# A change to a kernel

A Trainium2 kernel in raw Bass. Each change is traced through the code before it is run; then its result is given, and at the end why.

## The inputs

From the reference program:

~~~python
D_MODEL = 2048
BATCH = 1
SEQ = 256
DEPTH = 1
D_MIX = D_MODEL
C_CONV = D_MIX // 2
HEAD_DIM = 64
N_HEADS = (D_MIX - C_CONV) // HEAD_DIM
N_KV = 2
GROUP = N_HEADS // N_KV
ATTN_W = N_HEADS * HEAD_DIM
KV_W = N_KV * HEAD_DIM
CONV_WIDTH = 31
WINDOW = 128
BLOCK = 128
LN_EPS = 1e-5
NEG_INF = -1e30
DEEPNORM_ALPHA = (2 * DEPTH) ** 0.25
DEEPNORM_BETA = (8 * DEPTH) ** -0.25
SPLIT_SIZES = (C_CONV, C_CONV, C_CONV, ATTN_W, KV_W, KV_W, ATTN_W)
D_IN = sum(SPLIT_SIZES)
SPLIT_POINTS = tuple(int(p) for p in np.cumsum(SPLIT_SIZES)[:-1])
MEM_LEN = 256
EPS = 1e-6
NEG = -1e30
BIG = 1e30
NSA_HEADS = 8
NSA_KV_HEADS = 2
NSA_GROUP = NSA_HEADS // NSA_KV_HEADS
NSA_DK = 128
NSA_DV = 128
CMP_LEN = 32
CMP_STRIDE = 16
CMP_HIDDEN = 256
SEL_BLOCK = 64
SEL_TOP = 16
WINDOW_2 = 512
NSA_QBLOCK = 64
GLA_HEADS = 4
GLA_DK = 128
GLA_DV = 256
GLA_GATE_RANK = 16
GLA_GATE_NORM = 16.0
GLA_CHUNK = 64
D_MIX_2 = NSA_HEADS * NSA_DV + GLA_HEADS * GLA_DV
MEM_HEADS = 4
MEM_DH = 128
def setup_inputs(seed=0):
    out = dict(first_inputs(seed))
    for name, value in second_inputs(seed + 1).items():
        if name != "x":
            out[name + "_2"] = value
    return out
def setup_inputs(seed=0):
    import zlib
    import numpy as np
    out = dict(_drawn_inputs(seed))
    spreads = {}
    factors = {'b_in': 7.48,
     'conv_b': 6.968,
     'conv_ln_g': 2.712,
     'conv_ln_b': 8.0,
     'sinks': 8.0,
     'g_q_2': 2.92,
     'g_kc_2': 7.798,
     'g_ks_2': 5.559,
     'g_kw_2': 5.297,
     'b_gk_2': 3.714,
     'g_gla_out_2': 3.132,
     'g_cross_2': 8.0,
     'g_mem_2': 8.0,
     'g_cq_2': 8.0,
     'g_ck_2': 8.0,
     'g_ffn_2': 8.0}
    for name, (base, spread) in spreads.items():
        noise = np.random.default_rng([zlib.crc32(name.encode()), seed]).standard_normal(out[name].shape)
        drawn = base * np.exp(spread * noise) if base else spread * noise
        out[name] = jnp.asarray(drawn.astype(out[name].dtype))
    for name, factor in factors.items():
        out[name] = (out[name] * factor).astype(out[name].dtype)
    return out
~~~

## The kernel

This version passes the check below. Parts that the changes do not touch are left out, as marked.

~~~python
from contextlib import ExitStack
import concourse.bass as bass
from concourse import mybir
P = 128
ALU = mybir.AluOpType
ACT = mybir.ActivationFunctionType
F32 = mybir.dt.float32
F32R = mybir.dt.float32r
I32 = mybir.dt.int32
U8 = mybir.dt.uint8
AX_X = mybir.AxisListType.X
T = 256
TT = T // P
D = 2048
KT = D // P
NG = 512
STEP = 2
CHUNK = 4
LEAD = 3
NSLOT = 4
NRAW = 4
C = 1024
TAPS = 31
HEADS = 16
HD = 64
KVH = 2
ALPHA = 2.0 ** 0.25
LN_EPS = 1e-5
NEG = -1e30
EPS = 1e-6
QH = 8
DK = 128
NCMP = (T - 32) // 16 + 1
CMP_LEN = 32
GH = 4
DV = 256
MH = 4
# ... lines 38 to 42 left out
def stack_kernel(nc, a, out):
# ... lines 44 to 67 left out
    for part, (g0, n) in enumerate(PARTS):
# ... lines 69 to 77 left out
    G = {g["name"]: g for g in groups}
# ... lines 79 to 92 left out
    chunk_of_step = {}
# ... lines 94 to 96 left out
    n_steps = at_step
    step_cols = [g["n"] for g in groups for _ in range(g["ns"])]
    with ExitStack() as ctx:
        def sem(name):
            return ctx.enter_context(nc.semaphore(name))
# ... lines 102 to 104 left out
        ctx.enter_context(nc.sbuf_tensor("fence", [P, (nc.sbuf_usable_end - BASE) // 4 - 16], F32))
# ... lines 106 to 109 left out
        hi = put("hi", 32, [P, NSLOT, STEP * NG], F32R)
        lo = put("lo", 48, [P, NSLOT, STEP * NG], F32R)
        x = put("x", 64, [P, TT, D])
        aH = put("aH", 80, [P, KT, T], F32R)
        aL = put("aL", 96, [P, KT, T], F32R)
# ... lines 115 to 123 left out
        ident = const("ident", [P, P])
        ones = const("ones", [P, T])
        NCOL = 101
        cols = const("cols", [P, 229])
# ... lines 128 to 138 left out
        mv = const("mv", [P, TT, 2])
        assert small[0] <= nc.sbuf_usable_end - BASE, (small[0], nc.sbuf_usable_end - BASE)
        ps_g = [[ctx.enter_context(nc.psum_tensor(f"ps_g{p}{t}", [P, NG], F32)) for t in range(TT)]
                for p in range(2)]
        ps_m = [ctx.enter_context(nc.psum_tensor(f"ps_m{i}", [P, NG], F32)) for i in range(4)]
        s_raw = [sem(f"raw_landed{i}") for i in range(NRAW)]
        s_hi = sem("hi_ready")
        s_lo = sem("lo_ready")
        s_used = sem("steps_multiplied")
        s_direct = sem("direct_chunks_multiplied")
        s_free = [sem(f"pair{p}_evacuated") for p in range(2)]
# ... lines 150 to 152 left out
        s_pool = sem("constants_made")
# ... lines 154 to 161 left out
        def plus_steps(later):
            return 0 if later is None else later[0] * later[1]
        def wait_raw(e, chunk, later=None):
            turns = 0 if later is None else plus(later, 16 * later[1] // (CHUNK // STEP * NRAW))
            e.wait_ge(s_raw[chunk % NRAW], 16 * (chunk // NRAW + 1) + turns)
        def step_view(buf, s):
            n = step_cols[s]
            return buf[:, s % NSLOT, :STEP * n]
        def raw_view(s):
            c, n = chunk_of_step[s], step_cols[s]
            half = (s - chunks[c]["step"]) * STEP * n
            return raw[:, c % NRAW, half:half + STEP * n]
        def pair_of(g):
            return g["i"] % 2
        def evacuated(e, g, later=None):
            e.wait_ge(s_free[pair_of(g)], TT * (g["i"] // 2 + 1) + plus(later, TT))
        def psum_ready(e, g, later=None):
            e.wait_ge(s_used, g["s0"] + g["ns"] + plus_steps(later))
# ... lines 180 to 187 left out
        UNITS_GU = NG // P // 2
        def build_bank(name, u):
            return ps_m[u if name.startswith("gu") else (builds[name][0] + u) % 4]
        def build_pe(pe, name, src, before=None, only=None, later=None):
# ... lines 192 to 205 left out
        def build_act(act, name, dst, gain=None, before=None, only=None, later=None, offset=None):
# ... lines 207 to 223 left out
        def build_dve(dve, name, dst_hi, dst_lo, gain=None, only=None, later=None):
# ... lines 225 to 241 left out
        def A(buf, k0=0):
            return lambda k, n: buf[:, k0 + k:k0 + k + n, :]
        def A_at(buf, k0):
            return lambda k, n: buf[:, bass.ds(k0 + k, n), :]
        def gemm(pe, g, j, opH, opL, before=None, later=None):
# ... lines 247 to 267 left out
        def split_hi(act, s, later=None):
            if s >= n_steps:
                return
            wait_raw(act, chunk_of_step[s], later)
# ... lines 272 to 283 stand in the diff
        def bias_slot(e, name):
            i = bias_groups.index(name)
            e.wait_ge(s_bias[i % 2], 16 * (i // 2 + 1))
            return bias[:, i % 2, :G[name]["n"]]
        q_sb = put("q_sb", 112, [P, TT, C])
        qT = put("qT", 120, [P, 8, T])
        c_h = put("c_h", 128, [P, TT, C])
        gT = put("gT", 128, [P, 8, T])
        hT = put("hT", 136, [P, 8, T + TAPS - 1])
        cT = put("cT", 145.25, [P, 8, T])
        stg = put("stg", 153.25, [P, TT, NG])
        h_lin = put("h_lin", 153.25, [P, NG])
        kT = put("kT", 157.25, [P, KVH, T])
        v_sb = put("v_sb", 159.25, [P, TT, P])
        sS = put("sS", 160.25, [P, 2, 3 * P])
        pT = put("pT", 163.25, [P, 2, 3 * P])
        k_dup = put("k_dup", 163.25, [P, TT, KVH, 2, HD])
# ... lines 301 to 304 left out
        mean_sb = put("mean_sb", 166.75, [P, T])
        rstd_sb = put("rstd_sb", 144, [P, T])
# ... lines 307 to 312 left out
        CB, CLG, CLB, GM, GC, GME, GF, BGK, GQ, GKC, GKS, GKW, GCQ, GCK = (
# ... lines 314 to 323 left out
        s_stga = sem("staged_through_act")
        s_ch = sem("conv_input_ready")
        s_cht = sem("conv_input_transposed")
        s_pad = sem("conv_input_padded")
        s_hT = sem("conv_input_T_ready")
        s_conv = sem("conv_taps")
# ... lines 330 to 339 left out
        s_gat = sem("gate_transposed")
        s_gT = sem("gate_T_ready")
        s_lns = sem("conv_ln_sums")
        s_lnc = sem("conv_ln_steps")
# ... lines 344 to 350 left out
        yn = put("yn", 112, [P, TT, QH, DK])
# ... lines 352 to 372 left out
        nq = put("nq", 181.75, [P, TT, QH, DK])
# ... lines 374 to 384 left out
        gates = const("gates", [P, TT, 24])
# ... lines 386 to 409 left out
        ckn = put("ckn", 197.75, [P, TT, MH, DK])
        cvn = put("cvn", 201.75, [P, TT, MH * DK])
        cqn = put("cqn", 112, [P, TT, MH, DK])
        scr4 = put("scr4", 116, [P, TT, MH, DK])
# ... lines 414 to 420 left out
        guH = put("guH", 112, [P, 24, T], F32R)
        guL = put("guL", 136, [P, 24, T], F32R)
# ... lines 423 to 425 left out
        ss_m, ss_x2, ss_x3, colcq = st3[:, 0:2], st3[:, 2:4], st3[:, 4:6], st3[:, 6:7]
        ss_ck, ss_cq = st3[:, 8:16], st3[:, 16:24]
# ... lines 428 to 436 left out
        s_sqs = sem("squares_scratch")
        s_ffs = sem("ffn_scale_ready")
        sq_f = put("sq_f", 136, [P, D])
        s_var = sem("variances")
        s_sqrt = sem("square_roots")
# ... lines 442 to 453 left out
        s_cpv = sem("cmp_pv")
        s_cyn = sem("cmp_normalized")
        s_gsig = sem("gates_ready")
# ... lines 457 to 472 left out
        s_y2g = sem("gla_rows_ready")
# ... lines 474 to 479 stand in the diff
        def _(sp):
# ... lines 481 to 552 left out
        def _(pool):
            k = [0]
            def own(ins):
                k[0] += 1
                ins.then_inc(s_pool, 1)
                pool.wait_ge(s_pool, k[0])
            own(pool.memset(ident[:], 0.0))
# ... lines 560 to 566 stand in the diff
                own(pool.affine_select(out=mask1[:, P:], in_=mask1[:, P:], compare_op=ALU.is_gt, fill=NEG, base=0,
                                       pattern=[[1, 2 * P]], channel_multiplier=-1))
                own(pool.affine_select(out=mask1[:, P:], in_=mask1[:, P:], compare_op=ALU.is_ge, fill=NEG, base=P,
                                       pattern=[[-1, 2 * P]], channel_multiplier=1))
            def layer_two_constants():
# ... lines 572 to 589 left out
                                       pattern=[[P, TT]], channel_multiplier=1))
# ... lines 591 to 623 stand in the diff
        gla_units = {2: (4, 5), 3: (6,), 4: (7,)}
        @block.tensor
        def _(pe):
# ... lines 627 to 696 left out
            def attn_slot(i):
                if i in score_slot:
                    scores(score_slot[i])
                if i - 3 in score_slot:
                    probs_T(score_slot[i - 3])
# ... lines 702 to 709 stand in the diff
                    pe.wait_ge(s_gT, c)
                for t in range(TT):
                    last = pe.transpose(ps_m[1][:, t * P:(t + 1) * P],
                                        stg[:, t, (c % 4) * P:(c % 4 + 1) * P], ident[:])
# ... lines 714 to 724 stand in the diff
                    gemm(pe, g, j, A(aH), A(aL),
# ... lines 726 to 738 left out
# ... lines 739 to 752 stand in the diff
# ... lines 753 to 1107 left out
        def _(act):
# ... lines 1109 to 1134 left out
            def probs_copy(u):
                act.wait_ge(s_pt, u + 1)
                if u >= 2:
                    act.wait_ge(s_pv, u - 1)
                act.copy(pT[:, u % 2, :], ps_m[2][:, 0:3 * P]).then_inc(s_pTc, 1)
            def gate_copy(c):
                act.wait_ge(s_gat, c + 1)
                act.copy(gT[:, c, :], ps_m[1][:, 0:T]).then_inc(s_gT, 1)
            def attn_slot(i):
                if i - 1 in score_slot:
                    exps(score_slot[i - 1])
                if i - 4 in score_slot:
                    probs_copy(score_slot[i - 4])
            for g in groups[:11]:
                for j in range(g["ns"]):
# ... lines 1150 to 1166 left out
                        k_T()
# ... lines 1168 to 1198 stand in the diff
            for g in groups[11:15]:
# ... lines 1200 to 1436 left out
            for part, (g0, n) in enumerate(PARTS):
# ... lines 1438 to 1443 left out
                turn = NRAW * CHUNK // STEP
# ... lines 1445 to 1450 left out
        def _(dve):
            def link(ins):
# ... lines 1453 to 1459 stand in the diff
                last = dve.tensor_tensor(cols[:, dst:dst + 16], cols[:, src:src + 16], cols[:, GM:GM + 16], ALU.mult)
# ... lines 1461 to 1475 left out
            def evac(g, dst):
                psum_ready(dve, g)
                b = bias_slot(dve, g["name"])
                for t in range(TT):
                    dve.tensor_tensor(dst(t), ps_g[pair_of(g)][t][:, :g["n"]], b, ALU.add
                                      ).then_inc(s_free[pair_of(g)], 1)
            def evac_stage(i, name):
                g = G[name]
                psum_ready(dve, g)
                b = bias_slot(dve, name)
                if i == 3:
                    dve.wait_ge(s_gat, 4)
                if i == 4:
                    dve.wait_ge(s_gat, 8)
                for t in range(TT):
                    dve.tensor_tensor(stg[:, t, :], ps_g[pair_of(g)][t][:], b, ALU.add).then_inc(s_free[pair_of(g)], 1)
            def glu(j):
                dve.wait_ge(s_stga, j + 1)
                dve.tensor_tensor(c_h[:, :, j * NG:(j + 1) * NG], c_h[:, :, j * NG:(j + 1) * NG], stg[:],
                                  ALU.mult).then_inc(s_ch, 1)
            conv_order = [(half, k, c) for half in range(2) for k in range(TAPS) for c in range(4)]
            conv_at = [0]
            def conv(n):
                for half, k, c in conv_order[conv_at[0]:conv_at[0] + n]:
# ... lines 1500 to 1505 left out
                    src = hT[:, ct, k:k + T]
                    w = convw[:, ct, k:k + 1]
                    if k == 0:
                        dve.tensor_scalar(cT[:, ct, :], src, w, cols[:, CB + ct:CB + ct + 1], ALU.mult,
                                          ALU.add).then_inc(s_conv, 1)
                    else:
                        dve.wait_ge(s_conv, i - 3)
# ... lines 1513 to 1518 stand in the diff
                link(dve.scalar_tensor_tensor(out=sS[:, u % 2, :], in0=ps_m[0][:, 0:3 * P], scalar=HD ** -0.5,
# ... lines 1520 to 1524 left out
            def normalize(u):
                dve.wait_ge(s_pv, u + 1)
                link(dve.tensor_tensor(den[:, u, :], den[:, u, :], esk[:, u, :], ALU.add))
                link(dve.reciprocal(rden[:, u, :], den[:, u, :]))
                o = (u % 2) * 2 * HD
                for t in range(TT):
                    last = dve.tensor_scalar(q_sb[:, t, u * HD:(u + 1) * HD],
                                             ps_m[3][:, o + t * HD:o + (t + 1) * HD], rden[:, u, t:t + 1], None,
                                             ALU.mult)
                last.then_inc(s_yn, 1)
            def gate_attn(j):
                dve.wait_ge(s_stga, 5 + j)
                dve.wait_ge(s_yn, 8 * (j + 1))
                dve.tensor_tensor(q_sb[:, :, j * NG:(j + 1) * NG], q_sb[:, :, j * NG:(j + 1) * NG], stg[:],
                                  ALU.mult).then_inc(s_yat, 1)
# ... lines 1540 to 1551 stand in the diff
                    dve.wait_ge(s_lnc, LNC_READ_SUMS + 1)
                    dve.tensor_tensor(cT[:], cT[:], rstd_sb[:].unsqueeze(1).to_broadcast([P, 8, T]),
# ... lines 1554 to 1612 stand in the diff
            build_dve(dve, "yattn", A(aH, 8), A(aL, 8))
# ... lines 1614 to 1625 stand in the diff
                                      ).then_inc(s_free[pair_of(g)], 1)
# ... lines 1627 to 1639 left out
            def variance(ap, n, eps=EPS):
                dve.tensor_scalar(ap, ap, 1.0 / n, eps, ALU.mult, ALU.add).then_inc(s_var, 1)
# ... lines 1642 to 1648 left out
            def layer_norm_gain(q):
                c = slice(q * NG, (q + 1) * NG)
                dve.wait_ge(s_xt, built("h", 4 * q + 4))
                for i, op in ((0, ALU.mult), (1, ALU.add)):
                    last = dve.tensor_tensor(x[:, :, c], x[:, :, c],
                                             ln_rows[:, i, c].unsqueeze(1).to_broadcast([P, TT, NG]), op)
                    if i == 0:
                        link(last)
# ... lines 1657 to 1663 stand in the diff
                                             cols[:, HG + 2 * u + k:HG + 2 * u + k + 1],
                                             cols[:, HB + 2 * u + k:HB + 2 * u + k + 1], ALU.mult, ALU.add)
                link(last)
                dve.tensor_tensor(aL[:, 2 * u:2 * u + 2, :].rearrange("p k t -> p (k t)"), h_lin[:],
# ... lines 1668 to 1675 stand in the diff
            rooted(ss)
# ... lines 1677 to 1688 left out
            def q_rows(i):
# ... lines 1690 to 1697 stand in the diff
            def kv_rows(i, name, v_):
                g = G[name]
                psum_ready(dve, g)
                for t in range(TT):
                    take(g, t, stg2[:, t, 0:T], 0, T)
                    take(g, t, v_[:, t, :], T, 2 * T).then_inc(s_free[pair_of(g)], 1)
                evacuated(dve, g)
                rows = stg2[:, :, 0:T].rearrange("p t (h d) -> p t h d", h=KVH)
# ... lines 1706 to 1720 stand in the diff
                    for kv in range(KVH):
                        last = dve.tensor_tensor(
                            kp[:, i, 16 * h:16 * h + 16, kv, :],
# ... lines 1724 to 1731 stand in the diff
            for kv in range(KVH):
# ... lines 1733 to 1735 left out
            last.then_inc(s_c2v, 1)
# ... lines 1737 to 1746 stand in the diff
                last = dve.scalar_tensor_tensor(out=pc[:, :, h, 0:NCMP], in0=distc[:, :, 0:NCMP],
# ... lines 1748 to 1751 left out
# ... lines 1752 to 1763 stand in the diff
            for t in range(TT):
                dve.scalar_tensor_tensor(out=gates[:, t, :], in0=ps_g[pair_of(g)][t][:, 0:24], scalar=r2[:, t:t + 1],
                                         in1=bgate[:], op0=ALU.mult, op1=ALU.add)
# ... lines 1767 to 1781 stand in the diff
                if u >= 2:
                    dve.wait_ge(s_pt2, u - 1)
                link(dve.scalar_tensor_tensor(out=sS2[:, u % 2, :], in0=dist2[:], scalar=2.0 ** -(h + 1),
                                              in1=ps_m[2][:, 0:3 * P], op0=ALU.mult, op1=ALU.add))
                dve.tensor_reduce(mx2[:, u, 0:1], sS2[:, u % 2, 0:P], AX_X, ALU.max, negate=True)
                dve.tensor_reduce(mx2[:, u, 1:2], sS2[:, u % 2, P:], AX_X, ALU.max, negate=True).then_inc(s_sm2, 1)
            def normalize2(u):
# ... lines 1789 to 1794 left out
                for t in range(TT):
                    last = dve.scalar_tensor_tensor(out=yn[:, t, h, :], in0=ps_m[1][:, t * DK:(t + 1) * DK],
# ... lines 1797 to 1804 stand in the diff
# ... lines 1805 to 1847 left out
            def level_take(i):
                for h in range(TT if i < 8 else 1):
                    dve.wait_ge(s_gP, 2 * i + h + 1)
                    src = ps_m[2 + h][:].rearrange("p (g q) -> p g q", g=GH)
                    if i == 8:
                        dve.tensor_copy(sT[:, 2], src).then_inc(s_gS, 1)
                    else:
                        l = LEVELS if i == 0 else LEVELS - i
# ... lines 1856 to 1861 stand in the diff
            dve.wait_ge(s_gS, 1)
# ... lines 1863 to 1872 stand in the diff
# ... lines 1873 to 1890 left out
            dve.tensor_tensor(yn[:], yn[:], ss_n.rearrange("p (t h) -> p t h", t=TT).unsqueeze(3).to_broadcast(
# ... lines 1892 to 1903 stand in the diff
                          lambda k: cols[:, GNS:GNS + 1] if k < 8 else cols[:, GGL + k % 2:GGL + k % 2 + 1], only=us)
# ... lines 1905 to 1908 left out
# ... lines 1909 to 1915 stand in the diff
                psum_ready(dve, g, later)
                for t in range(TT):
                    c = x[:, t, bass.ds(j * NG + plus(later, 2 * NG), NG)]
# ... lines 1919 to 1939 stand in the diff
                    dve.tensor_scalar(dst[:, t].rearrange("p h d -> p (h d)"), ps_g[pair_of(g)][t][:], scale[:, t:t + 1],
                                      None, ALU.mult).then_inc(s_free[pair_of(g)], 1)
# ... lines 1942 to 1957 stand in the diff
                                  ALU.mult).then_inc(s_free[pair_of(g)], 1)
            for u in range(MH):
# ... lines 1960 to 1964 left out
# ... lines 1965 to 1981 stand in the diff
                if hidden is not None:
                    dve.wait_ge(s_xt, built(f"gu{hidden}", 4) + plus(later, UNITS_GU))
# ... lines 1984 to 1989 left out
            for part, (g0, n) in enumerate(PARTS):
                gate_up(g0)
# ... lines 1992 to 2000 stand in the diff
# ... lines 2001 to 2017 left out
~~~

## The check

Each version is built for the chip and then run in the instruction-level simulator with its race detector on. The run must end, and the outputs must be finite and agree with the reference within bounds. A version can fail by a data race, a semaphore race, a deadlock, NaN or inf, wrong values, a read of memory that it has not written, or a refusal by the build. The simulator fills memory that was never written with NaN and refuses most reads of bytes that still belong to an earlier tile.

## Change 1, to the kernel above

~~~diff
--- before.py
+++ after.py
@@ -272,12 +272,14 @@
             if s >= NSLOT:
                 act.wait_ge(s_used, s - NSLOT + 1 + plus_steps(later))
             act.copy(step_view(hi, s), raw_view(s)).then_inc(s_hi, 1)
-        def split_lo(pool, s, later=None):
-            pool.wait_ge(s_hi, s + 1 + plus_steps(later))
+        def split_lo(dve, s, later=None):
+            if s >= n_steps:
+                return
+            dve.wait_ge(s_hi, s + 1 + plus_steps(later))
             if s >= NSLOT:
-                pool.wait_ge(s_used, s - NSLOT + 1 + plus_steps(later))
-            pool.tensor_tensor(step_view(lo, s), raw_view(s), step_view(hi, s).bitcast(F32),
-                               ALU.subtract).then_inc(s_lo, 1)
+                dve.wait_ge(s_used, s - NSLOT + 1 + plus_steps(later))
+            dve.tensor_tensor(step_view(lo, s), raw_view(s), step_view(hi, s).bitcast(F32),
+                              ALU.subtract).then_inc(s_lo, 1)
         bias_groups = ["cv0", "cg0", "cv1", "cg1", "q0", "q1", "kv", "ga0", "ga1", "ag0", "ag1",
                        "wo0", "wo1", "wo2", "wo3"]
         bias_used = sem("output_bias_added")
@@ -474,6 +476,7 @@
         s_rl = sem("gla_gate_ready")
         s_mem = sem("mem_landed")
         conv_units = 8 * TAPS
+        LNI = 20
         LNC_READ_SUMS = 3
         n_dve = [0]
         @block.sync
@@ -560,7 +563,7 @@
             own(pool.affine_select(out=ident[:], in_=ident[:], compare_op=ALU.not_equal, fill=1.0, base=0,
                                    pattern=[[-1, P]], channel_multiplier=1))
             def window_mask():
-                pool.memset(ones[:], 1.0)
+                own(pool.memset(ones[:], 1.0))
                 own(pool.memset(mask1[:], 0.0))
                 own(pool.affine_select(out=mask1[:, 0:P], in_=mask1[:, 0:P], compare_op=ALU.is_ge, fill=NEG, base=0,
                                        pattern=[[-1, P]], channel_multiplier=1))
@@ -591,33 +594,11 @@
                 own(pool.memset(tri[:], 1.0))
                 own(pool.affine_select(out=tri[:], in_=tri[:], compare_op=ALU.is_gt, fill=0.0, base=0,
                                        pattern=[[1, P]], channel_multiplier=-1))
-            turn = NRAW * CHUNK // STEP
-            s = 0
-            while s < n_steps:
-                run = 1
-                while (s + run < n_steps and step_cols[s + run] == step_cols[s] and
-                       chunk_of_step[s + run] - chunk_of_step[s + run - 1] <= 1):
-                    run += 1
-                if s == G["kv"]["s0"]:
-                    window_mask()
-                if s == G["nwin"]["s0"]:
-                    layer_two_constants()
-                peeled = turn if s < NSLOT else 0
-                for i in range(peeled):
-                    split_lo(pool, s + i)
-                if s == 0:
-                    pool.memset(hT[:, :, 0:TAPS - 1], 0.0).then_inc(s_pad, 1)
-                n = (run - peeled) // turn
-                if n > 1:
-                    with pool.Fori(0, n) as it:
-                        for i in range(turn):
-                            split_lo(pool, s + peeled + i, (it, turn))
-                else:
-                    n = 0
-                for i in range(peeled + n * turn, run):
-                    split_lo(pool, s + i)
-                s += run
-        POOL_CONSTS = 18
+            pool.memset(hT[:, :, 0:TAPS - 1], 0.0).then_inc(s_pad, 1)
+            window_mask()
+            layer_two_constants()
+        WINDOW_CONSTS = 7
+        POOL_CONSTS = 19
         ga = G["ga0"]["s0"]
         nsa_units = {3 + 2 * u if u < 7 else 10 + u: u for u in range(2 * QH)}
         score_slot = {2 + 7 * u // 4: u for u in range(HEADS)}
@@ -702,8 +683,6 @@
                 if i - 5 in score_slot:
                     pv(score_slot[i - 5])
             def gate_T(c):
-                if c == 0:
-                    pe.wait_ge(s_lnc, LNC_READ_SUMS)
                 if c % 4 == 0:
                     pe.wait_ge(s_stga, 3 + c // 4)
                 if c >= 1:
@@ -714,11 +693,12 @@
                 last.then_inc(s_gat, 1)
             def channel_sum(i, src):
                 if i == 0:
+                    pe.wait_ge(s_pool, WINDOW_CONSTS)
                     pe.wait_ge(s_conv, conv_units)
                 else:
                     pe.wait_ge(s_lna, 1)
                 for c in range(8):
-                    last = pe.matmul(ps_m[1][:, 0:T], ones[:, 0:P], src[:, c, :], start=(c == 0), stop=(c == 7))
+                    last = pe.matmul(ps_m[1][:, T:2 * T], ones[:, 0:P], src[:, c, :], start=(c == 0), stop=(c == 7))
                 last.then_inc(s_lns, 1)
             for g in groups[:11]:
                 for j in range(g["ns"]):
@@ -739,14 +719,14 @@
                     if g["name"] == "ga0" and j == 1:
                         k_T()
                     i = g["s0"] + j - ga
-                    if i == 7:
+                    if i == LNI:
                         channel_sum(0, cT)
-                    if i == 11:
+                    if i == LNI + 3:
                         channel_sum(1, sq_sb)
-                    if 15 <= i < 19:
-                        gate_T(i - 15)
-                    if 22 <= i < 26:
-                        gate_T(4 + i - 22)
+                    if 10 <= i < 14:
+                        gate_T(i - 10)
+                    if 18 <= i < 22:
+                        gate_T(4 + i - 18)
                     if i >= 2:
                         attn_slot(i)
             def before_y(u):
@@ -1168,31 +1148,31 @@
                     i = g["s0"] + j - ga
                     if i >= 3:
                         attn_slot(i)
-                    if i == 9:
+                    if i == LNI + 2:
                         act.wait_ge(s_lnc, 2)
                         act.wait_ge(s_conv, conv_units)
                         act.activation(sq_sb[:], cT[:], ACT.Square).then_inc(s_lna, 1)
-                    if i == 12:
+                    if i == LNI + 4:
                         act.wait_ge(s_lnc, LNC_READ_SUMS)
                         act.activation(rstd_sb[:], rstd_sb[:], ACT.Sqrt).then_inc(s_lna, 1)
-                    if i == 14:
+                    if i == 9:
                         sigmoid(2, ACT.Silu)
-                    if 16 <= i < 20:
-                        gate_copy(i - 16)
-                    if i == 16:
+                    if 11 <= i < 15:
+                        gate_copy(i - 11)
+                    if i == LNI + 6:
                         act.wait_ge(s_lnc, LNC_READ_SUMS + 2)
                         for c in range(8):
                             last = act.activation(cT[:, c, :], cT[:, c, :], ACT.Silu,
                                                   scale=cols[:, CLG + c:CLG + c + 1],
                                                   bias=cols[:, CLB + c:CLB + c + 1])
                         last.then_inc(s_lna, 1)
-                    if i == 21:
+                    if i == 17:
                         sigmoid(3, ACT.Silu)
-                    if 23 <= i < 27:
-                        gate_copy(4 + i - 23)
-                    if i == 29:
+                    if 19 <= i < 23:
+                        gate_copy(4 + i - 19)
+                    if i == 25:
                         sigmoid(4, ACT.Silu)
-                    if i == 28:
+                    if i == LNI + 8:
                         act.wait_ge(s_lnc, LNC_READ_SUMS + 3)
                         act.copy(ycH[:], cT[:]).then_inc(s_ych, 1)
                     i = g["s0"] + j - ga
@@ -1453,7 +1433,19 @@
                 n_dve[0] += 1
                 ins.then_inc(s_dve, 1)
                 dve.wait_ge(s_dve, n_dve[0])
-            build_dve(dve, "x", A(aH), A(aL))
+            split_to = [0]
+            def keep_up(p):
+                for q in range(split_to[0], p + LEAD + 1):
+                    split_lo(dve, q)
+                    split_to[0] = q + 1
+            for u in range(3):
+                build_dve(dve, "x", A(aH), A(aL), only=[u])
+                keep_up(u - LEAD)
+            build_dve(dve, "x", A(aH), A(aL), only=[3])
+            for u in range(4, 8):
+                keep_up(u - 4)
+                build_dve(dve, "x", A(aH), A(aL), only=[u])
+            keep_up(7)
             dve.wait_ge(s_cols, 1)
             link(dve.tensor_copy(cols[:, 0:197], ps_m[2][:, 0:197]))
             for dst, src in ((HG, LNG), (HB, LNB)):
@@ -1513,6 +1505,8 @@
                         dve.scalar_tensor_tensor(out=cT[:, ct, :], in0=src, scalar=w, in1=cT[:, ct, :],
                                                  op0=ALU.mult, op1=ALU.add).then_inc(s_conv, 1)
             def softmax(u):
+                if u == 0:
+                    dve.wait_ge(s_pool, WINDOW_CONSTS)
                 dve.wait_ge(s_sc, u + 1)
                 if u >= 2:
                     dve.wait_ge(s_pt, u - 1)
@@ -1540,12 +1534,12 @@
             def layer_norm_sum(i):
                 dve.wait_ge(s_lns, i + 1)
                 if i == 0:
-                    dve.tensor_scalar(mean_sb[:], ps_m[1][:, 0:T], 1.0 / C, None, ALU.mult).then_inc(s_lnc, 1)
+                    dve.tensor_scalar(mean_sb[:], ps_m[1][:, T:2 * T], 1.0 / C, None, ALU.mult).then_inc(s_lnc, 1)
                     dve.wait_ge(s_lnc, 1)
                     dve.tensor_tensor(cT[:], cT[:], mean_sb[:].unsqueeze(1).to_broadcast([P, 8, T]),
                                       ALU.subtract).then_inc(s_lnc, 1)
                 else:
-                    dve.tensor_scalar(rstd_sb[:], ps_m[1][:, 0:T], 1.0 / C, LN_EPS, ALU.mult,
+                    dve.tensor_scalar(rstd_sb[:], ps_m[1][:, T:2 * T], 1.0 / C, LN_EPS, ALU.mult,
                                       ALU.add).then_inc(s_lnc, 1)
                     dve.wait_ge(s_lna, 2)
                     dve.reciprocal(rstd_sb[:], rstd_sb[:]).then_inc(s_lnc, 1)
@@ -1554,59 +1548,73 @@
                                       ALU.mult).then_inc(s_lnc, 1)
             def half(j):
                 return lambda t: c_h[:, t, j * NG:(j + 1) * NG]
-            evac(G["cv0"], half(0))
-            evac_stage(0, "cg0")
-            glu(0)
-            conv(40)
-            evac(G["cv1"], half(1))
-            conv(40)
-            dve.wait_ge(s_ch, 1)
-            evac_stage(1, "cg1")
-            glu(1)
-            conv(44)
-            evac(G["q0"], lambda t: q_sb[:, t, 0:NG])
-            conv(45)
-            evac(G["q1"], lambda t: q_sb[:, t, NG:])
-            conv(40)
-            g = G["kv"]
-            psum_ready(dve, g)
-            b = bias_slot(dve, "kv")
-            for t in range(TT):
-                src = ps_g[pair_of(g)][t]
-                for d in range(2):
-                    dve.tensor_tensor(k_dup[:, t, :, d, :], src[:, 0:P].rearrange("p (k d) -> p k d", k=KVH),
-                                      b[:, 0:P].rearrange("p (k d) -> p k d", k=KVH), ALU.add)
-                dve.tensor_tensor(v_sb[:, t, :], src[:, P:2 * P], b[:, P:2 * P], ALU.add
-                                  ).then_inc(s_free[pair_of(g)], 1)
-            for i in range(2, 36):
+            def conv_share(p):
+                if p >= 20:
+                    conv(min(4 + p % 2, conv_units - conv_at[0]))
+            def kv_evac():
+                g = G["kv"]
+                psum_ready(dve, g)
+                b = bias_slot(dve, "kv")
+                for t in range(TT):
+                    src = ps_g[pair_of(g)][t]
+                    for d in range(2):
+                        dve.tensor_tensor(k_dup[:, t, :, d, :], src[:, 0:P].rearrange("p (k d) -> p k d", k=KVH),
+                                          b[:, 0:P].rearrange("p (k d) -> p k d", k=KVH), ALU.add)
+                    dve.tensor_tensor(v_sb[:, t, :], src[:, P:2 * P], b[:, P:2 * P], ALU.add
+                                      ).then_inc(s_free[pair_of(g)], 1)
+            for p in range(8, G["wo0"]["s0"]):
+                keep_up(p)
+                if p == 8:
+                    evac(G["cv0"], half(0))
+                if p == 16:
+                    evac_stage(0, "cg0")
+                if p == 17:
+                    glu(0)
+                if p == 24:
+                    evac(G["cv1"], half(1))
+                if p == 32:
+                    dve.wait_ge(s_ch, 1)
+                    evac_stage(1, "cg1")
+                if p == 33:
+                    glu(1)
+                if p == 40:
+                    evac(G["q0"], lambda t: q_sb[:, t, 0:NG])
+                if p == 48:
+                    evac(G["q1"], lambda t: q_sb[:, t, NG:])
+                if p == 56:
+                    kv_evac()
+                i = p - ga
                 if i - 6 in score_slot:
                     normalize(score_slot[i - 6])
                 if i in score_slot:
                     softmax(score_slot[i])
-                if i < 7:
-                    conv(min(8, conv_units - conv_at[0]))
-                if i == 7:
-                    dve.wait_ge(s_conv, conv_units)
                 if i == 8:
-                    layer_norm_sum(0)
                     dve.wait_ge(s_ch, 2)
                     evac_stage(2, "ga0")
-                if i == 12:
+                if i == 16:
+                    evac_stage(3, "ga1")
+                if i == LNI:
+                    conv(conv_units - conv_at[0])
+                if i == LNI + 1:
+                    layer_norm_sum(0)
+                if i == LNI + 4:
                     layer_norm_sum(1)
-                if i == 19:
-                    evac_stage(3, "ga1")
-                if i == 26:
+                if i == 24:
+                    evac_stage(4, "ag0")
+                if i == LNI + 7:
                     dve.wait_ge(s_gT, 8)
                     dve.wait_ge(s_lna, 3)
                     dve.tensor_tensor(cT[:], cT[:], gT[:], ALU.mult).then_inc(s_lnc, 1)
-                if i == 27:
-                    evac_stage(4, "ag0")
-                if i == 30:
-                    gate_attn(0)
-                if i == 29:
+                if i == LNI + 9:
                     dve.wait_ge(s_ych, 1)
                     dve.tensor_tensor(ycL[:], cT[:], ycH[:].bitcast(F32), ALU.subtract).then_inc(s_ycl, 1)
+                conv_share(p)
+            for i in range(32, 36):
+                keep_up(ga + i)
+                if i - 6 in score_slot:
+                    normalize(score_slot[i - 6])
                 if i == 32:
+                    gate_attn(0)
                     dve.wait_ge(s_yat, 1)
                     evac_stage(5, "ag1")
             gate_attn(1)
@@ -1614,12 +1622,14 @@
             for j in range(4):
                 g = G[f"wo{j}"]
                 c = slice(j * NG, (j + 1) * NG)
+                keep_up(g["s0"] + 4)
                 b = bias_slot(dve, g["name"])
                 for t in range(TT):
                     last = dve.scalar_tensor_tensor(out=x[:, t, c], in0=x[:, t, c], scalar=ALPHA, in1=b,
                                                     op0=ALU.mult, op1=ALU.add)
                 last.then_inc(bias_used, 1)
                 dve.wait_ge(bias_used, j + 1)
+                keep_up(g["s0"] + 7)
                 psum_ready(dve, g)
                 for t in range(TT):
                     dve.tensor_tensor(x[:, t, c], x[:, t, c], ps_g[pair_of(g)][t][:], ALU.add
@@ -1657,7 +1667,10 @@
                 last.then_inc(s_x1, 1)
             dve.wait_ge(s_xn, 4)
             u0 = builds["h"][0]
+            nq0 = G["nq0"]["s0"]
             for u in range(8):
+                if u >= 4:
+                    keep_up(nq0 + u - 4)
                 dve.wait_ge(s_xh, u0 + u + 1)
                 for k in range(2):
                     last = dve.tensor_scalar(h_lin[:, k * T:(k + 1) * T], build_bank("h", u)[:, k * T:(k + 1) * T],
@@ -1668,8 +1681,9 @@
                                   aH[:, 2 * u:2 * u + 2, :].rearrange("p k t -> p (k t)").bitcast(F32),
                                   ALU.subtract).then_inc(s_xl, 1)
                 dve.wait_ge(s_xl, u0 + u + 1)
-                if u in (3, 4, 6, 7):
-                    layer_norm_gain((3, 4, 6, 7).index(u))
+            for q in range(4):
+                keep_up(nq0 + 4 + q)
+                layer_norm_gain(q)
             link(dve.tensor_scalar(colq, cols[:, GQ:GQ + 1], float(DK) ** -0.5, None, ALU.mult))
             dve.wait_ge(s_ss, 1)
             variance(ss, D)
@@ -1690,8 +1704,11 @@
                 evac_rows(f"nq{i}", lambda t: nq[:, t, 4 * i:4 * i + 4, :].rearrange("p h d -> p (h d)"))
                 rows = nq[:, :, 4 * i:4 * i + 4, :]
                 sums = ss_q[:, i].rearrange("p (t h) -> p t h", t=TT)
+                p = G[f"nq{i}"]["s0"] + 8
+                keep_up(p + 1)
                 head_squares(rows, stg2[:].rearrange("p t (h d) -> p t h d", h=4), sums)
                 variance(ss_q[:, i], DK)
+                keep_up(p + 2)
                 rooted(ss_q[:, i])
                 dve.tensor_tensor(rows, rows, sums.unsqueeze(3).to_broadcast([P, TT, 4, DK]),
                                   ALU.mult).then_inc(s_t2s, 1)
@@ -1706,15 +1723,19 @@
                 sums = ss_k[:, i].rearrange("p (t h) -> p t h", t=TT)
                 head_squares(rows, stg2[:, :, T:2 * T].rearrange("p t (h d) -> p t h d", h=KVH), sums)
                 variance(ss_k[:, i], DK)
+                keep_up(g["s0"] + 9)
                 rooted(ss_k[:, i])
                 dve.tensor_tensor(rows, rows, sums.unsqueeze(3).to_broadcast([P, TT, KVH, DK]),
                                   ALU.mult).then_inc(s_t2s, 1)
             q_rows(0)
+            keep_up(G["ncmp"]["s0"])
             q_rows(1)
+            keep_up(G["nslc"]["s0"])
             evac_rows("ncmp", lambda t: stg2[:, t, :])
             dve.memset(hidTv[:], 0.0).then_inc(s_c2v, 1)
             dve.memset(vc_bd[:], 0.0)
             dve.memset(pc[:], 0.0).then_inc(s_t2s, 1)
+            keep_up(G["nslc"]["s0"] + 4)
             dve.wait_ge(s_t2c, 6)
             for i, (src, pe0) in enumerate(((kcT, PEK), (vcT, PEV))):
                 for h in range(2):
@@ -1724,8 +1745,11 @@
                             src[:, kv, 16 * h:16 * h + 16 * NCMP].rearrange("p (n b) -> p b n", b=16),
                             cols[:, pe0 + 16 * h:pe0 + 16 * h + 16].unsqueeze(2).to_broadcast([P, 16, NCMP]), ALU.add)
                 last.then_inc(s_kp, 1)
+            keep_up(G["nwin"]["s0"])
             kv_rows(0, "nslc", vs)
+            keep_up(G["nwin"]["s0"] + 2)
             gla_masks()
+            keep_up(G["nwin"]["s0"] + 4)
             dve.wait_ge(s_c2, 1)
             link(dve.tensor_copy(kcn[:], ps_m[1][0:2 * NCMP, 0:P]))
             dve.wait_ge(s_t2s, 3)
@@ -1737,10 +1761,13 @@
             link(dve.tensor_tensor(sq_c[:], kcn[:], kcn[:], ALU.mult))
             link(dve.tensor_reduce(ss_c, sq_c[:], AX_X, ALU.add))
             variance(ss_c, DK)
+            keep_up(G["nwin"]["s0"] + 5)
             rooted(ss_c)
             dve.tensor_scalar(kcn[:], kcn[:], ss_c, None, ALU.mult).then_inc(s_t2s, 1)
+            keep_up(G["glq0"]["s0"])
             dve.wait_ge(s_t2c, 7)
             kv_rows(1, "nwin", vw)
+            keep_up(G["glq0"]["s0"] + 3)
             dve.wait_ge(s_csc, 1)
             src = ps_m[2][:, 0:256].rearrange("p (t h n) -> p t h n", t=TT, h=QH)
             for h in range(QH):
@@ -1752,12 +1779,15 @@
             pcv = pc[:, :, :, 0:NCMP].rearrange("p t h n -> p (t h) n")
             link(dve.tensor_reduce(mxc, pcv, AX_X, ALU.max))
             dve.tensor_tensor(pcv, pcv, mxc.unsqueeze(2).to_broadcast([P, TT * QH, NCMP]), ALU.subtract).then_inc(s_csm, 1)
+            keep_up(G["glq0"]["s0"] + 5)
             dve.wait_ge(s_cexp, 1)
             link(dve.tensor_reduce(denc, pcv, AX_X, ALU.add))
             link(dve.reciprocal(rc, denc))
             link(dve.tensor_tensor(rc.rearrange("p (t h) -> p t h", t=TT), rc.rearrange("p (t h) -> p t h", t=TT),
                                    visc[:].unsqueeze(2).to_broadcast([P, TT, QH]), ALU.mult))
             dve.tensor_tensor(pcv, pcv, rc.unsqueeze(2).to_broadcast([P, TT * QH, NCMP]), ALU.mult).then_inc(s_t2s, 1)
+            lq1 = G["lq1"]["s0"]
+            keep_up(lq1)
             g = G["glq0"]
             psum_ready(dve, g)
             dve.wait_ge(s_t2c, 11)
@@ -1767,15 +1797,6 @@
                 last = take(g, t, stg2[:, t, 0:T], 24, 24 + T)
                 last.then_inc(s_free[pair_of(g)], 1)
             evacuated(dve, g)
-            for i in range(4):
-                t, kv = i // KVH, i % KVH
-                if i == 0:
-                    dve.wait_ge(s_gsig, 1)
-                dve.wait_ge(s_cpv, i + 1)
-                gt = gates[:, t, :].rearrange("p (h b) -> p h b", b=3)[:, 4 * kv:4 * kv + 4, 0:1]
-                dve.tensor_tensor(yn[:, t, 4 * kv:4 * kv + 4, :], ps_m[1][:].rearrange("p (h d) -> p h d", h=4),
-                                  gt.to_broadcast([P, 4, DK]), ALU.mult).then_inc(s_cyn, 1)
-            dve.wait_ge(s_cyn, 4)
             def softmax2(u):
                 br, h = divmod(u, QH)
                 dve.wait_ge(s_sc2, u + 1)
@@ -1797,8 +1818,20 @@
                                                     scalar=rden2[:, u, t:t + 1], in1=yn[:, t, h, :], op0=ALU.mult,
                                                     op1=ALU.add)
                 last.then_inc(s_yn2, 1)
-            lq1 = G["lq1"]["s0"]
-            for i in range(3, 31):
+            for i in range(4):
+                t, kv = i // KVH, i % KVH
+                keep_up(lq1 + 1 + i)
+                if i == 0:
+                    dve.wait_ge(s_gsig, 1)
+                if i == 3:
+                    softmax2(0)
+                dve.wait_ge(s_cpv, i + 1)
+                gt = gates[:, t, :].rearrange("p (h b) -> p h b", b=3)[:, 4 * kv:4 * kv + 4, 0:1]
+                dve.tensor_tensor(yn[:, t, 4 * kv:4 * kv + 4, :], ps_m[1][:].rearrange("p (h d) -> p h d", h=4),
+                                  gt.to_broadcast([P, 4, DK]), ALU.mult).then_inc(s_cyn, 1)
+            dve.wait_ge(s_cyn, 4)
+            for i in range(4, 31):
+                keep_up(lq1 + i)
                 if i == 29:
                     dve.wait_ge(s_z, 3)
                     link(dve.scalar_tensor_tensor(out=gz[:], in0=gz[:], scalar=0.0, in1=QK[1][:], op0=ALU.min, op1=ALU.subtract))
@@ -1856,6 +1889,7 @@
                         dve.wait_ge(s_gS, 2 * i + h + 1)
                         dve.copy_predicated(sT[:, h], lmask[:, l, :].unsqueeze(1).to_broadcast([P, GH, P]), src
                                             ).then_inc(s_gS, 1)
+            keep_up(lq1 + 31)
             dve.wait_ge(s_t2c, 19)
             level_diff(1)
             dve.memset(sT[:], 0.0).then_inc(s_gS, 1)
@@ -1863,10 +1897,12 @@
             level_take(0)
             level_diff(2)
             for i in range(1, 9):
+                keep_up(lq1 + 30 + 2 * i)
                 level_operand(i)
                 if i + 2 <= 8:
                     dve.wait_ge(s_gQ, i)
                     level_diff(i + 2)
+                keep_up(lq1 + 31 + 2 * i)
                 level_take(i)
                 if i == 1:
                     evac_rows("lv0", lambda t: vl[:, t, 0:2, :].rearrange("p h v -> p (h v)"))
@@ -1892,12 +1928,14 @@
                 [P, TT, QH, DK]), ALU.mult).then_inc(s_y2n, 1)
             for i in range(4):
                 t, hp = divmod(i, 2)
+                keep_up(G["lr2"]["s0"] + 2 + i)
                 dve.wait_ge(s_go, i + 1)
                 dve.tensor_copy(yg[:, t, 2 * hp:2 * hp + 2, :].rearrange("p h v -> p (h v)"), ps_m[2 + i % 2][:]
                                 ).then_inc(s_goc, 1)
             dve.wait_ge(s_goc, 4)
             head_squares(yg[:], sc8[:], ss_g.rearrange("p (t h) -> p t h", t=TT))
             variance(ss_g, DV)
+            keep_up(G["lr2"]["s0"] + 7)
             evac_rows("lr2", lambda t: rl[:, t, 768:])
             def y2_lo(us):
                 build_dve(dve, "y2", A(aH), A(aL),
@@ -1909,7 +1947,9 @@
             dve.wait_ge(s_rl, 1)
             dve.tensor_tensor(yg[:].rearrange("p t h v -> p t (h v)"), yg[:].rearrange("p t h v -> p t (h v)"),
                               rl[:], ALU.mult).then_inc(s_y2g, 1)
-            y2_lo(range(4, 8))
+            for j in gla_units:
+                keep_up(G["w2o0"]["s0"] + j)
+                y2_lo(gla_units[j])
             def residual(name, later=None):
                 g = G[name]
                 j = int(name[-1])
@@ -1919,21 +1959,29 @@
                     dve.tensor_tensor(c, c, ps_g[pair_of(g)][t][:], ALU.add).then_inc(s_free[pair_of(g)], 1)
             def mem_units(us):
                 build_dve(dve, "mem", A(mH), A(mL), lambda k: cols[:, GME + k:GME + k + 1], only=us)
+            keep_up(G["w2o1"]["s0"])
             residual("w2o0")
+            keep_up(G["w2o2"]["s0"])
             residual("w2o1")
-            mem_units(range(0, 3))
-            residual("w2o2")
-            mem_units(range(3, 8))
+            for u in range(8):
+                keep_up(G["w2o2"]["s0"] + 5 + u)
+                if u == 3:
+                    residual("w2o2")
+                mem_units([u])
+            keep_up(G["w2o3"]["s0"] + 7)
             residual("w2o3")
             dve.wait_ge(s_sqs, 2)
             variance(ss_m, D)
             rooted(ss_m)
-            build_dve(dve, "hq", A(aH), A(aL), lambda k: cols[:, GC + k:GC + k + 1])
+            for u in range(8):
+                keep_up(G["mk"]["s0"] + 1 + u)
+                build_dve(dve, "hq", A(aH), A(aL), lambda k: cols[:, GC + k:GC + k + 1], only=[u])
+            keep_up(G["mq"]["s0"] + 1)
             dve.wait_ge(s_sqs, 4)
             variance(ss_x2, D)
             rooted(ss_x2)
             link(dve.tensor_scalar(colcq, cols[:, GCQ:GCQ + 1], float(DK) ** -0.5, None, ALU.mult))
-            def cross_rows(name, scale, dst, sums, scratch):
+            def cross_rows(name, scale, dst, sums, scratch, rooted_at):
                 g = G[name]
                 psum_ready(dve, g)
                 for t in range(TT):
@@ -1942,16 +1990,20 @@
                 evacuated(dve, g)
                 head_squares(dst[:], scratch[:], sums.rearrange("p (t h) -> p t h", t=TT))
                 variance(sums, DK)
+                keep_up(rooted_at)
                 rooted(sums)
                 dve.tensor_tensor(dst[:], dst[:], sums.rearrange("p (t h) -> p t h", t=TT).unsqueeze(3).to_broadcast(
                     [P, TT, MH, DK]), ALU.mult).then_inc(s_ckr, 1)
-            cross_rows("mk", ss_m, ckn, ss_ck, scr4)
-            cross_rows("mq", ss_x2, cqn, ss_cq, scr4)
+            cross_rows("mk", ss_m, ckn, ss_ck, scr4, G["mq"]["s0"] + 3)
+            keep_up(G["mv"]["s0"])
+            cross_rows("mq", ss_x2, cqn, ss_cq, scr4, G["mv"]["s0"] + 1)
             for u in range(MH):
+                keep_up(G["mv"]["s0"] + 4 + u // 2)
                 dve.wait_ge(s_sc3, u + 1)
                 dve.tensor_reduce(mx3[:, u, :], ps_m[2 * (u % 2)][:].rearrange("p (t m) -> p t m", t=TT), AX_X, ALU.max,
                                   negate=True).then_inc(s_sm3, 1)
             g = G["mv"]
+            keep_up(g["s0"] + 7)
             psum_ready(dve, g)
             for t in range(TT):
                 dve.tensor_scalar(cvn[:, t, :], ps_g[pair_of(g)][t][:], ss_m[:, t:t + 1], None,
@@ -1965,17 +2017,29 @@
                 last.then_inc(s_on, 1)
             build_dve(dve, "oc", A(ocH), A(ocL))
             for i in range(4):
+                keep_up(G[f"co{i}"]["s0"] + 1)
                 residual(f"co{i}")
-            build_dve(dve, "hf", A(aH), A(aL), lambda k: cols[:, GF + k:GF + k + 1])
-            dve.wait_ge(s_sqs, 6)
-            variance(ss_x3, D)
-            roots[0] += 1
-            dve.wait_ge(s_sqrt, roots[0])
-            dve.reciprocal(ss_x3, ss_x3).then_inc(s_ffs, 1)
-            dve.wait_ge(s_ffs, 1)
+            def hf_lo(us):
+                build_dve(dve, "hf", A(aH), A(aL), lambda k: cols[:, GF + k:GF + k + 1], only=us)
+            hf_lo(range(0, 4))
+            def ffn_scale():
+                dve.wait_ge(s_sqs, 6)
+                variance(ss_x3, D)
+                roots[0] += 1
+                dve.wait_ge(s_sqrt, roots[0])
+                dve.reciprocal(ss_x3, ss_x3).then_inc(s_ffs, 1)
+                dve.wait_ge(s_ffs, 1)
             def gate_up(i, hidden=None, at=None, later=None):
-                if hidden is not None:
-                    build_dve(dve, f"gu{hidden}", A_at(guH, at), A_at(guL, at), later=later)
+                for j in range(8):
+                    split_lo(dve, G[f"fg{i}"]["s0"] + j + LEAD, later)
+                    if i == 0 and j < 4:
+                        hf_lo([j + 4])
+                    if i == 0 and j == 7:
+                        ffn_scale()
+                    if j == 3 and hidden is not None:
+                        build_dve(dve, f"gu{hidden}", A_at(guH, at), A_at(guL, at), later=later)
+                for j in range(8):
+                    split_lo(dve, G[f"fu{i}"]["s0"] + j + LEAD, later)
                 g = G[f"fu{i}"]
                 evacuated(dve, G[f"fg{i}"], later)
                 psum_ready(dve, g, later)
@@ -1992,9 +2056,11 @@
                 with dve.Fori(0, n - 1) as it:
                     gate_up(g0 + 1, g0, it * (NG // P), (it, 2 * KT // STEP))
                 build_dve(dve, f"gu{g0 + n - 1}", A(guH, 4 * (n - 1)), A(guL, 4 * (n - 1)))
-                with dve.Fori(0, 2) as it:
-                    for i in range(2):
-                        residual(f"fd{part}{i}", (it, 2 * G[f"fd{part}0"]["ns"]))
+                split_to[0] = G[f"fd{part}0"]["s0"] + LEAD
+                for i in range(4):
+                    g = G[f"fd{part}{i}"]
+                    keep_up(g["s0"] + g["ns"] - 1)
+                    residual(f"fd{part}{i}")
 _INS = ["x", "w_in", "b_in", "conv_w", "conv_b", "conv_ln_g", "conv_ln_b", "sinks", "w_out", "b_out", "ln_g", "ln_b",
         "mem_2", "g_mix_2", "w_in_2", "b_nsa_gate_2", "g_q_2", "g_kc_2", "g_ks_2", "g_kw_2", "pe_k_2", "pe_v_2",
         "w_ck1_2", "w_ck2_2", "w_cv1_2", "w_cv2_2", "g_nsa_out_2", "w_gk2_2", "b_gk_2", "g_gla_out_2", "w_out_2",
~~~

### Trace

1. Inventory, in diff order.
- `split_lo` moves from Pool to DVE and returns for `s >= n_steps`. It touches `lo`, `raw`, `hi`, `s_hi`, `s_used`, `s_lo`.
- `LNI = 20`. The `ones` memset becomes `own`.
- The Pool step loop is deleted. The `hT` pad, `window_mask()` and `layer_two_constants()` run once. `WINDOW_CONSTS = 7`, `POOL_CONSTS = 19`.
- PE: `gate_T` loses its `s_lnc` wait, `channel_sum` moves to `ps_m[1][:, T:2*T]` with a new `s_pool` wait, and slots are renumbered.
- ACT: Square, Sqrt, Silu and gate-copy slots are renumbered.
- DVE: `keep_up` is added and x building interleaved. `conv_share` and a loop over `p` from 8 replace the straight sequence. `layer_norm_sum` reads the new half, and `gate_attn(0)` moves to i=32.
- DVE, later groups: `keep_up` calls through wo, h, nq, GLA, w2o, mem, co and fd, with `split_lo` called directly in the FFN's `gate_up`. `softmax2(0)` moves from the slot loop into the compressed-branch multiply loop, `hf` is split, and the DVE fd loop is unrolled.

2. Pool counts. `ident` gives memset 1 and select 2. `window_mask` gives ones 3, mask memset 4 and three selects, ending at 7. That matches `WINDOW_CONSTS`. One more `own` turns 18 into 19. Both first users printed wait: `channel_sum(0)` and `softmax(0)` each on `s_pool >= 7`. `mask1` and `ones` are therefore complete. Do the layer-two constants now land too early, over a live buffer? Their placement and waits are left out, so nothing printed settles it.

3. Operands. `tensor_tensor(step_view(lo, s), raw_view(s), step_view(hi, s).bitcast(F32), ALU.subtract)` reads two SBUF tensors and writes SBUF from partition 0. This is legal on VectorE, and both inputs start in the same quadrant. `s_hi >= s + 1` orders raw and hi; `s_used >= s - 3` frees the lo slot.

4. Start of DVE. u=0,1,2 give `keep_up(-3..-1)`, splitting steps 0, 1, 2. Unit 3 follows. u=4 splits step 3. u=5 splits step 4, which waits `s_used >= 1`. Can PE finish step 0 with units 5 to 7 unbuilt? A step is two k-tiles, which is one unit, and units 0 to 4 are built. Transposes for unit 7 reuse unit 3's bank, already consumed. u=7 splits step 6 and needs `s_used >= 3`. `keep_up(7)` splits 7 to 10, the last on `s_used >= 7`, with all units built. No cycle appears, provided PE waits per unit (left out).

5. First groups: ga = 56. At p=8 lo reaches step 11, so `evac(cv0)` needing `s_used >= 8` can be met. At p=16 lo reaches 19 and cg0 needs 16. At p=24, 32, 40, 48, 56 the same margin holds. ACT at step p splits p+3, which needs `s_used` p, so it also follows.

6. Convolution count. From p=20 the share is 4, 5, 4, 5. Through p=73 it is 27 × 9 = 243; p=74 gives 247; p=75 gives the last one. At p=76 `conv(conv_units - conv_at[0])` is empty. `channel_sum(0)` at i=20 waits `s_conv >= 248`, already issued. The deleted DVE wait on `s_conv` is covered: `layer_norm_sum(0)` waits `s_lns`, raised after PE's `s_conv` wait.

7. Gates. ga0 is staged on DVE at i=8, Silu on ACT at 9, `gate_T(0..3)` at 10 to 13, copies at 11 to 14. ga1 staging at 16 waits `s_gat >= 4`, met at 13. ga1 Silu is at 17, `gate_T(4..7)` at 18 to 21, and ag0 staging at 24 waits `s_gat >= 8`. `stg` is never overwritten early. `gT` overlays `c_h`, whose transposes precede `gate_T` on PE if they sit in the left-out earlier slots.

8. Layer norm. DVE at 21 waits for PE at 20. Square on ACT at 22 needs `s_lnc` 2 from 21. `channel_sum(1)` at 23 needs `s_lna` 1. DVE at 24 raises `s_lnc` 3, ACT at 24 takes the root and raises `s_lna` 2, then DVE reaches 5. ACT Silu at 26 needs 5; the DVE product at 27 needs `s_lna` 3 and `s_gT` 8; ACT copies at 28; DVE subtracts at 29. Every wait is met by an earlier or equal slot, and the lead of three steps covers PE.

9. Bank `ps_m[1]`. Do the halves collide? `channel_sum(0)` writes columns 256 to 511; `gate_T(6)` follows on PE into 0 to 255, gated by `s_gT >= 6`, not by DVE's read at i=21. DVE reads columns 256 to 511 on `s_lns >= 1`. The bytes are disjoint, so no value is lost, and the matmul group closes before the transpose, so written-bits do no harm. The bank, however, is shared and unordered. The PSUM page of the Trainium skill says any two engines on one bank and quadrant at once raise an error, even at disjoint columns. Likewise `channel_sum(1)` is not ordered after `gate_copy(7)`, since Square precedes that copy on ACT.

10. Weight of step 9. The printed `normalize` reads `ps_m[3][:, o + ...]` with `o = (u % 2) * 2 * HD`, an alternation between two column ranges hinting that PE fills one range while DVE reads the other. The pv wait is left out, so this is only a hint that disjoint columns are tolerated by the check. The overlap stays open.

11. Output projection. wo0 begins at 88. `keep_up(91)` reaches step 94. `keep_up(92)` waits `s_used >= 92`, which is the yc half, and yattn is built before it. `keep_up(95)` needs step 94, then `psum_ready` needs 96 with lo at 98. wo3 ends with lo at 122. h units 4 to 7 split 123 to 126, needing `s_used` 120 to 123 with units 0 to 3 or more built.

12. `gate_attn(0)` at i=32 waits `s_yn >= 8` and `s_stga >= 5`, both from earlier slots, before ag1 overwrites `stg`.

13. FFN. `co3` ends with lo at fg0+2, if each co group has two steps, and `gate_up` starts at fg0+3. The last fu split reaches fd0+2, and `split_to` is set to fd0+3. The last fd `keep_up` reaches the next fg+2. Inside the loop the stride is 16 steps, a multiple of four slots, and `s_hi`, `s_used` targets advance by 16. The `gu` build after j=3 has lo out to fg+6; PE's transposes must sit within that (left out).

14. `y2_lo(gla_units[j])`: w2o0+2 to +4 needs `s_used` of only 2 to 4 steps, covered by units 0 to 3 and those built meanwhile.

15. Weighing. No deadlock, stale read or miscount follows from the printed lines. The riskiest new access is DVE's read of `ps_m[1][:, T:2*T]` beside `gate_T(6)`. Its bytes are closed by the column split and `s_lns`, but its bank is not closed, so B is the main alternative, with a deadlock in unseen PE slots next. The forecast leans narrowly to a pass.

Verdict before the run: it passes the check (chance of passing: 57 in 100).

### Result

The version failed with a data race.

~~~text
PsumBankConflict: PSUM bank conflict (core 0): PE WRITE(ps_m1) and the earlier Activation READ(ps_m1) both use PSUM bank 5, partitions 0-31, and nothing orders them: the earlier instruction is Activation instruction #149 and engine PE is only synchronized with Activation instructions through #143.
Prior Instruction I-8403 : ACT TensorCopy wait:S[gate_transposed]>=6 out=[dt.float32@gT_74_set+1280:[[2048, 128], [1, 256]]] in=[dt.float32@ps_m1_set:[[512, 128], [1, 256]]]  update:S[gate_T_ready]++1
Current Instruction I-2215 :  PE Matmult wait:S[conv_taps]>=248 out=[dt.float32@ps_m1_set+256:[[512, 128], [1, 256]]] in=[dt.float32@cT_76_set:[[2048, 128], [1, 256]], dt.float32@ones_56_set:[[256, 128], [1, 128]]] start_tensor_calc=True stop_tensor_calc=False tile_size=(128, 128) tile_position=(0, 0) 
~~~

## Trying a fix

The message sets PE's first matmul of `channel_sum(0, cT)` (`conv_taps` >= 248, columns 256 on of `ps_m1`) against ACT's `gate_copy(5)` (`gate_transposed` >= 6), a read of columns 0 to 255 of the same bank. PE runs `gate_T(5)` at slot 19 after only `s_gT >= 5`; slot 20 runs the sum before `gate_T(6)`, so copy 5 is unordered. `LNI = 20` set this off: column halves separate bytes, not the bank. Step 9 saw the bank shared but named other pairs: `gate_T(6)` beside DVE's mean read, and `gate_copy(7)` beside `channel_sum(1, sq_sb)`. A repair must keep all gate traffic out of the sums. A DVE wait in `gate_T(6)` would deadlock, since DVE slot 21 first needs that slot's scores; so the sums start at slot 22, behind `s_gT >= 8`.

~~~diff
--- before.py
+++ after.py
@@ -477,5 +477,5 @@
         s_mem = sem("mem_landed")
         conv_units = 8 * TAPS
-        LNI = 20
+        LNI = 22
         LNC_READ_SUMS = 3
         n_dve = [0]
@@ -695,4 +695,5 @@
                 if i == 0:
                     pe.wait_ge(s_pool, WINDOW_CONSTS)
+                    pe.wait_ge(s_gT, 8)
                     pe.wait_ge(s_conv, conv_units)
                 else:
~~~

`gate_T(7)` is at PE slot 21 and its copy at ACT slot 22, so `s_gT >= 8` closes all gate reads before either sum; `channel_sum(1)` inherits that order. The copy needs nothing from PE slot 22. The last shifted work, `ycL`, falls at slot 31, still inside the loop ending at step 87. Left-out buffer overlays or waits could dislike the two-slot delay, and a second fault in later groups may have been hidden. Chance of passing: 71 in 100.

The patched version passed the check.

The run confirms that the patched order passes the check; it was not run on a chip. The patch cures the fault: `s_gT >= 8` orders the sums after all eight gate copies, and `LNI = 22` lets PE reach that wait with `gate_T(7)` issued. No run tested either hunk alone. It gives up the overlap of the first sum with gate copy 5 and of the second with gate copy 7, which the bank rule forbids anyway; copy 6 already followed the first sum's matmuls through `gate_T(6)` and preceded the second's through Square on ACT. "A repair must keep all gate traffic out" is too strong: gate traffic may run between the sums' accesses where waits order every pair of accesses by two engines.

## Why change 1 failed

The Trainium skill's PSUM page decides it: two engines' accesses to one bank and quadrant have to be ordered, even at disjoint columns. Before the change the sums stood at slots 7 and 11, and `gate_T(0)` waited for `s_lnc >= LNC_READ_SUMS` before the first gate transpose. On a chip, the page says, overlapping accesses raise `PSUM_COLLISION` and colliding reads mostly return wrong data; whether these two overlap in time there is not known.

The trace in hindsight. Step 9 wrote "The bank, however, is shared and unordered" but never asked what orders the first sum after the copy of the transpose just before it. Its clause "The bytes are disjoint, so no value is lost" is false for a chip, where colliding accesses at disjoint columns can lose data.

Step 10 then weakened the finding with the `ps_m[3]` offsets in `normalize`. Alternating column ranges say nothing about ordering, since a wait can order them. That guess was set above the page's rule, and step 15 forecast a pass.

Step 1 listed the loss of the `s_lnc` wait in `gate_T`, but no step traced what it had protected: the gate transposes came after DVE's reads of the sums. Step 9's first pair is ordered after all: DVE's slot 21 waits for that slot's scores, which PE issues after `gate_T(6)`, before it reads the sum. The sums now stand among the gate slots, where the old wait at `c == 0` would deadlock. The reported pair, and step 9's second one, come from moving the sums behind gate copies with no wait of their own. In the patched version no gate transpose follows the sums, and all copies finish first, so neither of step 9's pairs remains.

To carry over. When a change moves one use of a PSUM bank among another's, or drops a wait between them, check that waits, direct or through a chain, order every pair of accesses by different engines to the same bank and quadrant; splitting the bank by columns does not replace that order.
